# A change to a kernel

A Trainium2 kernel in Tile. Each change is traced through the code before it is run; then its result is given, and at the end why.

## The inputs

From the reference program:

~~~python
D_MODEL = 1024
BATCH = 1
SEQ = 1024
DEPTH = 2
DEC_BATCH = 1
DEC_SEQ = 256
PAST_LEN = 128
GRID_W = 64
HEAD_DIM = 64
N_Q_HEADS = 8
N_KV_HEADS = 2
Q_PER_KV = N_Q_HEADS // N_KV_HEADS
Q_WIDTH = N_Q_HEADS * HEAD_DIM
KV_WIDTH = N_KV_HEADS * HEAD_DIM
SG_GROUPS = 8
SG_GROUP_DIM = 64
SG_WIDTH = SG_GROUPS * SG_GROUP_DIM
CHUNK = 128
Q_BLOCK = 128
D_FF = 2048
CONV_W = 3
ROPE_THETA = 10000.0
EPS = 1e-6
IN_WIDTH = Q_WIDTH + 2 * KV_WIDTH + 2 * SG_WIDTH + 2 * D_MODEL
kernel_name = "hybrid_gqa_gmlp_convffn_encoder"
_drawn_inputs = setup_inputs
def setup_inputs(seed: int = 0) -> dict:
    key = jax.random.key(seed)
    ks = jax.random.split(key, 20)
    f32 = jnp.float32
    def nrm(k, shape, fan_in):
        return jax.random.normal(k, shape, f32) * (fan_in ** -0.5)
    def gain(k, shape):
        return 1.0 + 0.02 * jax.random.normal(k, shape, f32)
    return {
        "x_prompt": jax.random.normal(ks[0], (BATCH, SEQ, D_MODEL), f32),
        "x_sample": jax.random.normal(ks[1], (DEC_BATCH, DEC_SEQ, D_MODEL), f32),
        "attn_norm_g": gain(ks[2], (DEPTH, D_MODEL)),
        "w_in": nrm(ks[3], (DEPTH, D_MODEL, IN_WIDTH), D_MODEL),
        "q_norm_g": gain(ks[4], (DEPTH, HEAD_DIM)),
        "k_norm_g": gain(ks[5], (DEPTH, HEAD_DIM)),
        "sg_norm_g": gain(ks[6], (DEPTH, SG_WIDTH)),
        "sg_w": nrm(ks[7], (DEPTH, SG_GROUPS, CHUNK, CHUNK), CHUNK),
        "sg_b": gain(ks[8], (DEPTH, SG_GROUPS, CHUNK)),
        "w_branch_a": nrm(ks[9], (DEPTH, Q_WIDTH, D_MODEL), Q_WIDTH),
        "w_branch_b": nrm(ks[10], (DEPTH, SG_WIDTH, D_MODEL), SG_WIDTH),
        "w_mix_out": nrm(ks[11], (DEPTH, D_MODEL, D_MODEL), D_MODEL),
        "ffn_norm_g": gain(ks[12], (DEPTH, D_MODEL)),
        "w_up": nrm(ks[13], (DEPTH, D_MODEL, 2 * D_FF), D_MODEL),
        "conv_w": nrm(ks[14], (DEPTH, CONV_W, 2 * D_FF), CONV_W),
        "conv_b": 0.02 * jax.random.normal(ks[15], (DEPTH, 2 * D_FF), f32),
        "w_down": nrm(ks[16], (DEPTH, D_FF, D_MODEL), D_FF),
        "final_norm_g": gain(ks[17], (D_MODEL,)),
    }
def setup_inputs(seed=0):
    import zlib
    import numpy as np
    out = dict(_drawn_inputs(seed))
    spreads = {}
    factors = {'attn_norm_g': 2.934,
     'q_norm_g': 8.0,
     'k_norm_g': 8.0,
     'sg_norm_g': 5.447,
     'sg_b': 5.84,
     'ffn_norm_g': 2.788,
     'conv_b': 2.707,
     'final_norm_g': 2.871}
    for name, (base, spread) in spreads.items():
        noise = np.random.default_rng([zlib.crc32(name.encode()), seed]).standard_normal(out[name].shape)
        drawn = base * np.exp(spread * noise) if base else spread * noise
        out[name] = __import__('jax').numpy.asarray(drawn.astype(out[name].dtype))
    for name, factor in factors.items():
        out[name] = (out[name] * factor).astype(out[name].dtype)
    return out
~~~

## The kernel

This version passes the check below. Parts that the changes do not touch are left out, as marked.

~~~python
import math
from contextlib import ExitStack
import numpy as np
import concourse.bass as bass
import concourse.tile as tile
from concourse import mybir
from concourse._compat import with_exitstack
from concourse.masks import make_identity
F32 = mybir.dt.float32
F32R = mybir.dt.float32r
AF = mybir.ActivationFunctionType
ALU = mybir.AluOpType
AX = mybir.AxisListType
P = 128
D = 1024
S_P, S_S = 1024, 256
NT = S_P + S_S
DEPTH = 2
# ... lines 19 to 22 left out
EPS = 1e-6
GO = (0, 512, 1024)
GN = (512, 512, 256)
GORDER = (2, 0, 1)
# ... lines 27 to 29 left out
C_ATT, C_FFN, C_FIN, C_SG, C_CW, C_CB = 0, 16, 32, 40, 48, 48 + 192
NCV = 48 + 192 + 64
class FM:
    def __init__(self, alloc, nk, dt, name):
        self.nk, self.dt, self.name, self.alloc = nk, dt, name, alloc
        self.slots = [None, None, None]
    def per(self, g):
        return min(self.nk, 2 if g < 2 else 4)
    def make(self, g):
        if self.slots[g] is None:
            per = self.per(g)
            self.slots[g] = [
                self.alloc([P, per, GN[g]], self.dt, f"{self.name}_{g}_{i}")
                for i in range(self.nk // per)
            ]
        return self
    def slot(self, g, i):
        return self.slots[g][i]
    def ch(self, g, k):
        per = self.per(g)
        return self.slots[g][k // per][:, k % per, :]
    def tok(self, t, k):
        g = min(t // 4, 2)
        o = t * P - GO[g]
        return self.ch(g, k)[:, o : o + P]
class FMR:
    def __init__(self, hi, lo):
        self.h, self.l, self.n = hi, lo, 2 * len(hi)
    def hi(self, k):
        return self.h[k // 2][:, k % 2]
    def lo(self, k):
        return self.l[k // 2][:, k % 2]
@with_exitstack
def encoder_trunk(ctx, tc, xT, wts, sgw, sgb, cvec, qkg, rope, yT):
    nc = tc.nc
    ctx.enter_context(tc.manual_schedule())
    cpool = ctx.enter_context(tc.tile_pool(name="cpool", bufs=1))
    wpool = ctx.enter_context(tc.tile_pool(name="wpool", bufs=8))
# ... lines 68 to 71 left out
    smpool = ctx.enter_context(tc.tile_pool(name="smpool", bufs=4))
# ... lines 73 to 75 left out
    def salloc(shape, dt, name):
        return spool.tile(shape, dt, name=name, tag="s")
    def talloc(shape, dt, name):
        return tpool.tile(shape, dt, name=name, tag="t")
    def two():
        return p2.tile([P, S_P], F32, name="two", tag="two")
    def one():
# ... lines 83 to 90 stand in the diff
    nc.sync.dma_start(out=cv, in_=cvec)
    class Weights:
        def __init__(self):
            self.nst = 0
            self.nsp = 0
            self.st = {}
            self.hl = {}
        def fetch(self, upto):
            while self.nst < min(upto, DEPTH * TILES_PER_LAYER):
# ... lines 100 to 103 left out
        def split(self, engs, parts=1):
            i = self.nsp
            self.fetch(i + 1)
            st = self.st.pop(i)
            hi = wpool.tile([P, 1024], F32R, name=f"wh{i}", tag="w")
            lo = wpool.tile([P, 1024], F32R, name=f"wl{i}", tag="w")
            nc.scalar.copy(out=hi, in_=st)
            self.hl[i] = (hi, lo)
            self.nsp += 1
            n = 1024 // parts
            for j in range(parts):
                c = slice(j * n, (j + 1) * n)
                engs[i % len(engs)].tensor_tensor(
                    out=lo[:, c], in0=st[:, c], in1=hi[:, c].bitcast(F32), op=ALU.subtract
                )
                if j == parts - 1:
                    self.fetch(i + 4)
                yield
        def ensure(self, upto, engs=None):
            while self.nsp < min(upto, DEPTH * TILES_PER_LAYER):
                for _ in self.split(engs or (nc.gpsimd,)):
                    pass
        def __getitem__(self, i):
            return self.hl[i]
    W = Weights()
    both = (nc.vector, nc.gpsimd)
    def wk(i, j, n):
        hi, lo = W[i]
        return hi[:, j * n : (j + 1) * n], lo[:, j * n : (j + 1) * n]
# ... lines 133 to 138 left out
    def split_lo(out, in_, hi, eng):
        eng.tensor_tensor(out=out, in0=in_, in1=hi.bitcast(F32), op=ALU.subtract)
    def rsqrt_small(dst, src, n):
        nc.gpsimd.tensor_tensor(out=dst, in0=src, in1=nhalf[:, :n], op=ALU.pow)
    deferred = []
    def pop_deferred():
        if deferred:
            deferred.pop(0)()
    def flush_deferred():
        while deferred:
            deferred.pop(0)()
    rstd_b = cpool.tile([P, NT], F32, name="rstd_b")
    rstd_t = cpool.tile([P, 16], F32, name="rstd_t")
# ... lines 152 to 172 stand in the diff
            else:
                src = self.x.slot(2, i // 2)[:, 2 * (i % 2) : 2 * (i % 2) + 2, :]
            nc.scalar.activation(out=sq, in_=src, func=AF.Square)
            if i == 0:
# ... lines 177 to 215 stand in the diff
            n = GN[g]
            def step(i):
# ... lines 218 to 227 stand in the diff
                    in_=xs,
                )
            return [lambda i=i: step(i) for i in range(8 // per)]
    def feature_group(ps, g, wb, ahi, alo, nk):
        out = ps[0][:, GO[g] : GO[g] + GN[g]] if g < 2 else ps[1][:, : GN[2]]
        for k in range(nk):
            whi, wlo = wb(k)
            mm3(out, whi, wlo, ahi.ch(g, k), alo.ch(g, k), k == 0, k == nk - 1)
    def feature_chunk(wb, ahi, alo, nk):
        ps = (two(), one())
        for g in GORDER:
            feature_group(ps, g, wb, ahi, alo, nk)
        return ps
    def times(out, ps, in1):
        return [
            lambda: nc.vector.tensor_tensor(out=out[:, :S_P], in0=ps[0], in1=in1[:, :S_P], op=ALU.mult),
            lambda: nc.vector.tensor_tensor(
                out=out[:, S_P:], in0=ps[1][:, :S_S], in1=in1[:, S_P:], op=ALU.mult
            ),
        ]
    def run(fs):
        for f in fs:
            f()
    def token_rows(ps, t, wi, per, n):
        for k in range(8):
            token_k(ps, t, k, wi, per, n)
            yield k
    def token_k(ps, t, k, wi, per, n):
        whi, wlo = wk(wi + k // per, k % per, n)
        nc.tensor.matmul(out=ps, lhsT=hhi.tok(t, k), rhs=whi, start=(k == 0), stop=False)
        nc.tensor.matmul(out=ps, lhsT=hhi.tok(t, k), rhs=wlo, start=False, stop=False)
        nc.tensor.matmul(out=ps, lhsT=hlo.tok(t, k), rhs=whi, start=False, stop=(k == 7))
    def move_x(src, dst, xx, g, load, only=None):
        per = xx.per(g)
        for i in range(8 // per) if only is None else (only,):
            d = (src if load else dst)[i * per * P : (i + 1) * per * P, GO[g] : GO[g] + GN[g]].rearrange(
# ... lines 264 to 268 left out
                nc.sync.dma_start(out=d, in_=xx.slot(g, i))
    x = FM(salloc, 8, F32, "x0")
    hhi, hlo = FM(salloc, 8, F32R, "hh0"), FM(salloc, 8, F32R, "hl0")
    norm = Norm(x, C_ATT, hhi, hlo)
    for g in range(3):
        x.make(g)
    for i in range(4):
# ... lines 276 to 285 stand in the diff
            xs_dram = xT
        else:
            xs_dram = dpool.tile([D, NT], F32, name="xspill")
            for g in range(3):
                move_x(None, xs_dram, x, g, False)
        x = None
        sgw_t = mpool.tile([P, 1024], F32, name="sgw_t", tag="m")
# ... lines 293 to 295 left out
        W.ensure(wb0 + 4)
        vsn = [salloc([P, 2, 512], F32, f"vsn{t}") for t in range(NTILE // 2)]
        vps = {}
        def vs_mm(t, last=False):
            vps[t] = one()
            for k in token_rows(vps[t], t, wb0, 2, 512):
                if last and k % 2 == 1:
                    W.ensure(wb0 + 4 + k // 2 + 1, both)
        def vs_post(t):
            dst = vsn[t // 2][:, t % 2]
            nc.scalar.activation(
                out=dst, in_=vps.pop(t), func=AF.Gelu_apprx_tanh, scale=rstd_t[:, t : t + 1]
            )
            sq = talloc([P, 512], F32, "vsq")
            ss = smpool.tile([P, 1], F32, name="vss", tag="vss")
            nc.scalar.activation(out=sq, in_=dst, func=AF.Square, accum_out=ss)
            v = smpool.tile([P, 1], F32, name="vv", tag="vv")
            nc.vector.tensor_scalar(
                out=v, in0=ss, scalar1=1.0 / 512, scalar2=EPS, op0=ALU.mult, op1=ALU.add
            )
            r = smpool.tile([P, 1], F32, name="vr", tag="vr")
            rsqrt_small(r, v, 1)
            nc.vector.tensor_scalar_mul(dst, dst, r)
        if l == 0:
            for h in range(2):
                ps = two()
                vps[2 * h], vps[2 * h + 1] = ps[:, :512], ps[:, 512:]
            for kp in range(4):
                for t in range(4):
                    for k in (2 * kp, 2 * kp + 1):
                        token_k(vps[t], t, k, wb0, 2, 512)
            for i in range(4):
                norm.pair(1, i)
            vs_mm(4)
            norm.stat(0)
            for t in range(4):
# ... lines 332 to 366 stand in the diff
            uslo.make(g)
        def spatial(c, gu):
            gate = talloc([P, NT], F32, "gate")
            for tp in range(NTILE // 2):
                pso = one()
                for j in range(2):
                    nc.tensor.matmul(
# ... lines 374 to 377 left out
                for hf in range(2):
                    rows = slice(64 * hf, 64 * hf + 64)
                    nc.vector.scalar_tensor_tensor(
                        out=gate[rows, tp * 256 : (tp + 1) * 256].rearrange("p (t n) -> p t n", t=2),
                        in0=pso[rows].rearrange("p (t b n) -> p t b n", t=2, b=2)[:, :, hf, :],
                        scalar=cv[rows, C_SG + 4 * l + c : C_SG + 4 * l + c + 1],
                        in1=sgb_t[rows, c].unsqueeze(1).to_broadcast([64, 2, P]),
                        op0=ALU.mult, op1=ALU.add,
                    )
            nc.vector.tensor_tensor(out=gu, in0=gu, in1=gate, op=ALU.mult)
            for g in range(3):
                hi = ushi.ch(g, c)
                src = gu[:, GO[g] : GO[g] + GN[g]]
                split_hi(hi, src)
                split_lo(uslo.ch(g, c), src, hi, nc.gpsimd)
# ... lines 393 to 398 stand in the diff
            nc.scalar.activation(out=gu, in_=gu, func=AF.Gelu_apprx_tanh)
            spatial(c, gu)
        tb_d, ga_d = [], []
        base = wb0 + 8
        for c in range(8):
            gbi = base + 3 * (c // 2) + (0 if c % 2 == 0 else 2)
            wbi = base + 3 * (c // 2) + 1
            ps = feature_chunk(lambda k: wk(gbi, k, P), hhi, hlo, 8)
            if c % 2 == 0:
                W.ensure(gbi + 4)
            sg = talloc([P, NT], F32, "sgb")
            run(times(sg, ps, rstd_b))
            nc.scalar.activation(out=sg, in_=sg, func=AF.Sigmoid)
            ps = feature_chunk(lambda k: wk(wbi, (c % 2) * 4 + k, P), ushi, uslo, 4)
            if c % 2 == 1:
                W.ensure(gbi + 4)
            run(times(sg, ps, sg))
# ... lines 416 to 420 left out
        for i in range(2):
            r = mpool.tile([P, 2, 8, HD], F32, name=f"rope{i}", tag="m")
            nc.sync.dma_start(out=r, in_=rope)
            gq = talloc([P, 2, HD], F32, f"qkg{i}")
# ... lines 425 to 427 left out
            nc.vector.tensor_tensor(
                out=r, in0=r, in1=gq.unsqueeze(2).to_broadcast([P, 2, 8, HD]), op=ALU.mult
# ... lines 430 to 432 left out
        base = wb0 + 20
        for c in range(8):
            ps = feature_chunk(lambda k: wk(base + c, k, P), hhi, hlo, 8)
            W.ensure(base + c + 4)
            sg = talloc([P, NT], F32, "sga")
            run(times(sg, ps, rstd_b))
# ... lines 439 to 442 left out
        def rope1(src, nh, i, t, tmp):
            n = nh * HD
            pos = t if t < 8 else t - 8
            sq, t1 = tmp[:, 0:n], tmp[:, n : 2 * n]
            nc.scalar.activation(out=sq, in_=src, func=AF.Square, scale=rstd_t[:, t : t + 1])
            ss = smpool.tile([P, 8], F32, name="qss", tag="qss")
            r = smpool.tile([P, 8], F32, name="qr", tag="qr")
            t3 = t1.rearrange("p (h d) -> p h d", d=HD)
            nc.vector.tensor_tensor(
                out=t3, in0=src.rearrange("p (h d) -> p h d", d=HD),
                in1=rA[i][:, pos].unsqueeze(1).to_broadcast([P, nh, HD]), op=ALU.mult,
            )
            nc.vector.tensor_reduce(
                out=ss[:, :nh], in_=sq.rearrange("p (h d) -> p h d", d=HD), axis=AX.X, op=ALU.add
            )
            nc.vector.tensor_scalar(
                out=ss[:, :nh], in0=ss[:, :nh], scalar1=1.0 / HD, scalar2=EPS, op0=ALU.mult, op1=ALU.add
            )
            rsqrt_small(r[:, :nh], ss[:, :nh], nh)
            s4 = src.rearrange("p (h f b d) -> p h f b d", f=2, b=2, d=16)
            o4 = sq.rearrange("p (h f b d) -> p h f b d", f=2, b=2, d=16)
            b4 = rB[i][:, pos].rearrange("p (f b d) -> p f b d", b=2, d=16)
            for b in range(2):
                nc.vector.tensor_tensor(
                    out=o4[:, :, :, b], in0=s4[:, :, :, 1 - b],
                    in1=b4[:, :, b].unsqueeze(1).to_broadcast([P, nh, 2, 16]), op=ALU.mult,
                )
            nc.vector.tensor_tensor(out=t1, in0=t1, in1=sq, op=ALU.add)
            return t3, r[:, :nh]
        def rope2(t3, r, nh, t):
            nc.vector.scalar_tensor_tensor(
                out=t3, in0=t3, scalar=rstd_t[:, t : t + 1],
                in1=r.unsqueeze(2).to_broadcast([P, nh, HD]), op0=ALU.mult, op1=ALU.mult,
            )
        torder = (8, 9, 0, 1, 2, 3, 4, 5, 6, 7)
        qi = wb0 + 28
        kvi = qi + 4
# ... lines 480 to 489 stand in the diff
                    if last and k in (1, 3):
                        W.ensure(kvi + k // 2 + 1, both)
                yield
            def s1(self):
                tmp = talloc([P, 1280], F32, "rt")
                self.t3, self.r = rope1(self.ps, NH, 0, self.t, tmp)
            def s2(self):
# ... lines 497 to 499 left out
                split_lo(self.qq[:, :, 1], self.t3, self.qq[:, :, 0], nc.gpsimd)
            def tr(self):
                qT[self.t] = salloc([P, NH, P], F32R, f"qT{self.t}")
                pst = two()
                for h in range(NH):
                    nc.tensor.transpose(
                        pst[:, h * P : (h + 1) * P],
                        self.qq[:, h].rearrange("p a d -> p (a d)").bitcast(F32), ident,
                    )
                nc.scalar.copy(out=qT[self.t].rearrange("p h n -> p (h n)"), in_=pst)
        class KVTile:
            def __init__(self, t):
                self.t = t
            def mm(self):
                self.ps = one()
# ... lines 515 to 517 left out
            def s1(self):
                t, ps = self.t, self.ps
                rx = rstd_t[:, t : t + 1]
                v3 = ps[:, 128:256].rearrange("p (h d) -> p h d", d=HD)
                g = min(t // 4, 2)
                if kG[g] is None:
# ... lines 524 to 529 left out
                dst = vG[g][:, t % 4]
                self.tmp = talloc([P, 1280], F32, "rt")
                self.t3, self.r = rope1(ps[:, 0:128], 2, 1, t, self.tmp)
                nc.scalar.activation(out=dst[:, :, 0:HD], in_=v3, func=AF.Identity, scale=rx)
                nc.vector.scalar_tensor_tensor(
                    out=dst[:, :, HD:P], in0=v3, scalar=rx, in1=dst[:, :, 0:HD].bitcast(F32),
                    op0=ALU.mult, op1=ALU.subtract,
# ... lines 537 to 562 left out
        class Unit:
# ... lines 564 to 584 left out
            def expo(self, a):
# ... lines 586 to 592 left out
                nc.scalar.activation(
                    out=p[:, : self.nk], in_=self.ps[a][:, : self.nk], func=AF.Exp, bias=self.m[a],
                    scale=1.0, accum_out=s,
                )
                self.p[a], self.s[a] = p, s
            def scale(self, a):
# ... lines 599 to 604 left out
            def transposes(self, a):
# ... lines 606 to 616 left out
                for b in range(0, nb, 4):
# ... lines 618 to 623 left out
                    hi = self.pT[b // 4][0][:, :, a * P : (a + 1) * P]
                    lo = self.pT[b // 4][1][:, :, a * P : (a + 1) * P]
# ... lines 626 to 629 left out
            def pv(self, part):
                nb = self.nk // P
                if part == 0:
                    self.po = one()[:, :256]
                for b in range(nb * part // 2, nb * (part + 1) // 2):
# ... lines 635 to 641 left out
            def out1(self):
                ps = self.po
                self.ot = ot = smpool.tile([P, 2, P], F32, name="ot", tag="ot", bufs=2)
                nc.scalar.copy(out=ot[0:64, 0], in_=ps[64:128, 0:128])
                nc.scalar.copy(out=ot[64:128, 0], in_=ps[0:64, 128:256])
            def out2(self):
                ps, ot = self.po, self.ot
                for a in range(2):
                    rows = slice(64 * a, 64 * a + 64)
                    nc.vector.tensor_tensor(
                        out=ot[rows, 1], in0=ps[rows, a * P : (a + 1) * P], in1=ot[rows, 0], op=ALU.add
                    )
            def out3(self):
                ot = self.ot
                g = min(self.t // 4, 2)
                ohi.make(g)
                olo.make(g)
                hi = ohi.tok(self.t, self.hp)
                nc.scalar.copy(out=hi, in_=ot[:, 1])
                nc.gpsimd.tensor_tensor(
                    out=olo.tok(self.t, self.hp), in0=ot[:, 1], in1=hi.bitcast(F32), op=ALU.subtract
                )
        units = [Unit(t, hp) for t in torder for hp in range(4)]
        heads = [(u, a) for u in units for a in range(2)]
        nh = len(heads)
        def stage(f, n):
            if n < nh:
                u, a = heads[n]
                f(u, a)
        def attention_step(n):
            if n == -1:
                for i in range(2):
                    stage(Unit.scores, i)
                    stage(Unit.expo, i)
                stage(Unit.scale, 0)
# ... lines 677 to 682 stand in the diff
            if n >= 5 and n % 2 == 1:
                heads[n - 5][0].out2()
# ... lines 685 to 692 stand in the diff
        for i, job in enumerate(jobs):
            for half in job.mm():
                if i >= NTILE + 4:
                    attention_step(step)
                    step += 1
            if i >= 2:
                jobs[i - 2].tr()
# ... lines 700 to 702 left out
        hhi = hlo = None
        jobs[-1].s2()
        jobs[-2].tr()
        attention_step(step)
        jobs[-1].tr()
        jobs = None
        prep = None
        for n in range(step + 1, nh):
            attention_step(n)
            if 24 <= n < 40:
                if n % 4 == 0:
# ... lines 714 to 719 stand in the diff
        u.out2()
        u.out3()
        def last_pv():
            u = units[-1]
            u.pv(0)
            u.pv(1)
            u.out1()
            u.out2()
            u.out3()
        x = FM(salloc, 8, F32, f"xm{l}")
        gates = {}
        def load_gates(c):
            a = talloc([P, NT], F32, "ga_s")
            b = talloc([P, NT], F32, "tb_s")
# ... lines 734 to 744 left out
        def put(op, k, buf):
            for g in range(3):
                src = buf[:, GO[g] : GO[g] + GN[g]]
                split_hi(op[g].hi(k), src)
                split_lo(op[g].lo(k), src, op[g].hi(k), nc.gpsimd)
        def merge(c, tile_i, op, k, later, mid=None):
            ps = (two(), one())
            for g in (2, 0, 1):
                if g == 1 and mid is not None:
                    mid()
                feature_group(ps, g, lambda k: wk(tile_i, (c % 2) * 4 + k, P), ohi, olo, 4)
            a, b = gates.pop(c)
# ... lines 757 to 760 left out
            fs = times(a, ps, a) + [
                lambda: nc.gpsimd.tensor_tensor(out=a, in0=a, in1=b, op=ALU.add),
                fin,
            ]
            if later:
                deferred.extend(fs)
            else:
                run(fs)
        def accumulate(op, g, oc, wblock, xx):
            ps = one()[:, : GN[g]]
            n = op[g].n
            for k in range(n):
                whi, wlo = wblock(oc, k)
                mm3(ps, whi, wlo, op[g].hi(k), op[g].lo(k), k == 0, k == n - 1)
            dst = xx.ch(g, oc)
            nc.vector.tensor_tensor(out=dst, in0=dst, in1=ps, op=ALU.add)
            pop_deferred()
        def round_mid(op, tile_i, xx):
            wblock = lambda oc, k: wk(tile_i + oc // 4, (oc % 4) * 2 + k, P)
            for oc in range(8):
                for g in range(3):
                    accumulate(op, g, oc, wblock, xx)
                if oc % 4 == 3:
                    W.ensure(tile_i + oc // 4 + 4)
            flush_deferred()
        def round_last(op, tile_i, xx, nm, final=False):
            n = op[0].n
            per = 8 // n
            wblock = lambda oc, k: wk(tile_i + oc // per, (oc % per) * n + k, P)
# ... lines 790 to 813 stand in the diff
        for g in range(3):
            x.make(g)
            move_x(xs_dram, None, x, g, True)
        wi = wb0 + 34
        m0 = operand(2, "m0")
        merge(0, wi, m0, 0, False, mid=last_pv)
        load_gates(1)
        units = heads = None
        merge(1, wi, m0, 1, False)
        W.ensure(wi + 4)
        m1 = operand(2, "m1")
        merge(2, wi + 1, m1, 0, False)
        merge(3, wi + 1, m1, 1, True)
        W.ensure(wi + 5)
        round_mid(m0, wi + 2, x)
        m0 = None
        m2 = operand(4, "m2")
        for c in range(4, 8):
            merge(c, wi + 4 + (c - 4) // 2, m2, c - 4, c == 7)
            if c % 2 == 1:
                W.ensure(wi + 8 + (c - 4) // 2)
        round_mid(m1, wi + 6, x)
        kG = vG = qT = m1 = None
        hhi, hlo = FM(salloc, 8, F32R, "hhf"), FM(salloc, 8, F32R, "hlf")
        norm = Norm(x, C_FFN + 8 * l, hhi, hlo)
        round_last(m2, wi + 8, x, norm)
        wi += 12
        m2 = ohi = olo = None
        def conv(ps, j):
            raw = talloc([P, NT], F32, "raw")
            dst = talloc([P, NT], F32, "conv")
            c0 = C_CW + l * 96 + j
            w0, w1, w2 = (cv[:, c0 + 32 * i : c0 + 32 * i + 1] for i in range(3))
            bias = cv[:, C_CB + l * 32 + j : C_CB + l * 32 + j + 1]
            def tap(o, n, w, shift):
                d = dst[:, o : o + n]
                nc.vector.scalar_tensor_tensor(
                    out=d, in0=raw[:, o + shift : o + shift + n], scalar=w, in1=d,
                    op0=ALU.mult, op1=ALU.add,
                )
            return dst, times(raw, ps, rstd_b) + [
                lambda: nc.scalar.activation(out=dst, in_=raw, func=AF.Identity, scale=w1, bias=bias),
                lambda: tap(1, 511, w0, -1),
                lambda: tap(512, 512, w0, -1),
                lambda: tap(0, 512, w2, 1),
                lambda: tap(512, 511, w2, 1),
                lambda: tap(S_P + 1, S_S - 1, w0, -1),
                lambda: tap(S_P, S_S - 1, w2, 1),
            ]
        acts = {}
        gbuf = {}
        def up_g(j, ps, later):
            buf, fs = conv(ps, j)
            gbuf[j] = buf
            fs.append(lambda: nc.scalar.activation(out=buf, in_=buf, func=AF.Gelu_apprx_tanh))
            if later:
                deferred.extend(fs)
            else:
                run(fs)
        def up_v(j, ps):
            if j % 2 == 0:
                acts[j // 2] = operand(2, "act")
# ... lines 876 to 879 left out
            run(fs)
            nc.vector.tensor_tensor(out=buf, in0=buf, in1=gbuf.pop(j), op=ALU.mult)
            put(acts[j // 2], j % 2, buf)
        def up_v_last(j, ps):
            raw = talloc([P, NT], F32, "raw")
            dst = talloc([P, NT], F32, "conv")
            gt = gbuf.pop(j)
            op = acts[j // 2]
            c0 = C_CW + l * 96 + 16 + j
            w0, w1, w2 = (cv[:, c0 + 32 * i : c0 + 32 * i + 1] for i in range(3))
            bias = cv[:, C_CB + l * 32 + 16 + j : C_CB + l * 32 + 16 + j + 1]
            def part(g):
                return slice(GO[g], GO[g] + GN[g])
            def first(g):
                src = ps[0][:, part(g)] if g < 2 else ps[1][:, :S_S]
                nc.vector.tensor_tensor(out=raw[:, part(g)], in0=src, in1=rstd_b[:, part(g)], op=ALU.mult)
                nc.scalar.activation(
                    out=dst[:, part(g)], in_=raw[:, part(g)], func=AF.Identity, scale=w1, bias=bias
                )
            def tap(o, n, w, shift):
                nc.vector.scalar_tensor_tensor(
# ... lines 901 to 933 stand in the diff
        wi += 2
        for j in range(1, 16):
            ps = feature_chunk(lambda k: wk(wi, k, P), hhi, hlo, 8)
            W.ensure(wi + 4)
            wi += 1
            if j % 2 == 0:
                up_g(j, ps, True)
                round_mid(acts.pop(j // 2 - 1), wi, x)
                wi += 2
            else:
                up_g(j, ps, False)
            ps = feature_chunk(lambda k: wk(wi, k, P), hhi, hlo, 8)
            W.ensure(wi + 4)
            wi += 1
            up_v(j, ps)
        if l < DEPTH - 1:
            hhi, hlo = FM(salloc, 8, F32R, "hhn"), FM(salloc, 8, F32R, "hln")
            norm = Norm(x, C_ATT + 8 * (l + 1), hhi, hlo)
        else:
            hhi = hlo = None
            norm = Norm(x, C_FIN, None, None)
        round_last(acts.pop(7), wi, x, norm, final=l == DEPTH - 1)
def _pack_weights(w_in, wa, wb, wm, wu, wd):
    w_in = w_in.reshape(8, P, -1)
    out = []
    def cols(w, c0, n, ks):
        return w[ks, :, c0 : c0 + n].transpose(1, 0, 2).reshape(P, -1)
    def kblock(w, c0):
        return cols(w, c0, P, slice(0, 8))
    for i in range(4):
        out.append(cols(w_in, CVS, 512, slice(2 * i, 2 * i + 2)))
    for c in range(4):
        out.append(kblock(w_in, CU + c * P))
    def branch(w, c):
        w4 = w.reshape(4, P, D)
        return np.concatenate([cols(w4, (c + j) * P, P, slice(0, 4)) for j in range(2)], axis=1)
    for c in range(0, 8, 2):
        out.append(kblock(w_in, CGB + c * P))
        out.append(branch(wb, c))
# ... lines 973 to 979 left out
    def rnd(w, r):
        wr = w.reshape(-1, P, D)[2 * r : 2 * r + 2]
# ... lines 982 to 985 left out
    out.extend(rnd(wm, 0))
    out.append(branch(wa, 4))
    out.append(branch(wa, 6))
    out.extend(rnd(wm, 1))
    last = wm.reshape(8, P, 8, P)[4:].transpose(1, 2, 0, 3)
    out.extend(last[:, 2 * i : 2 * i + 2].reshape(P, 1024) for i in range(4))
    wu = wu.reshape(8, P, -1)
    for j in range(16):
        out.append(kblock(wu, j * P))
        if j >= 2 and j % 2 == 0:
            out.extend(rnd(wd, j // 2 - 1))
        out.append(kblock(wu, (16 + j) * P))
    out.extend(rnd(wd, 7))
    return np.stack(out)
def _rope_tables():
    half = HD // 2
    t = np.arange(S_P)
# ... lines 1003 to 1010 left out
def _layout(i):
# ... lines 1012 to 1028 left out
    a["cvec"] = np.ascontiguousarray(
        np.concatenate(
# ... lines 1031 to 1034 left out
            axis=1,
# ... lines 1036 to 1068 left out
~~~

## The check

Each version is built for the chip and then run in the instruction-level simulator with its race detector on. The run must end, and the outputs must be finite and agree with the reference within bounds. A version can fail by a data race, a semaphore race, a deadlock, NaN or inf, wrong values, a read of memory that it has not written, or a refusal by the build. The simulator fills memory that was never written with NaN and refuses most reads of bytes that still belong to an earlier tile. Tile gives a tile its slot at its first write; tiles of one tag take their slots in the order in which the code first writes them, while other ready work may be reordered; a deadlock over slots is found when the kernel is built.

## Change 1, to the kernel above

~~~diff
--- before.py
+++ after.py
@@ -83,8 +83,11 @@
         return p1.tile([P, 512], F32, name="one", tag="one")
     ident = cpool.tile([P, P], F32, name="ident")
     make_identity(nc, ident)
-    ones = cpool.tile([P, P], F32, name="ones")
+    ones_r = cpool.tile([P, P], F32R, name="ones_r")
+    ones = ones_r.bitcast(F32)
     nc.vector.memset(ones, 1.0)
+    warm = cpool.tile([P, 1], F32, name="warm")
+    nc.scalar.activation(out=warm, in_=ones[:, 0:1], func=AF.Identity)
     nhalf = cpool.tile([P, 16], F32, name="nhalf")
     nc.vector.memset(nhalf, -0.5)
     cv = cpool.tile([P, NCV], F32, name="cv")
@@ -152,21 +155,19 @@
     class Norm:
         def __init__(self, x, gcol, hhi, hlo):
             self.x, self.gcol, self.hhi, self.hlo = x, gcol, hhi, hlo
-            self.acc = {}
-        def pair(self, g, i, eng=None):
+            self.acc, self.diag = {}, {}
+        def parts(self, g, k):
+            self.hhi.make(g)
+            self.hlo.make(g)
+            xs, hi = self.x.ch(g, k), self.hhi.ch(g, k)
+            gk = cv[:, self.gcol + k : self.gcol + k + 1]
+            nc.scalar.activation(out=hi, in_=xs, func=AF.Identity, scale=gk)
+            nc.vector.scalar_tensor_tensor(
+                out=self.hlo.ch(g, k), in0=xs, scalar=gk, in1=hi.bitcast(F32),
+                op0=ALU.mult, op1=ALU.subtract,
+            )
+        def squares(self, g, i):
             n = GN[g]
-            eng = eng or nc.gpsimd
-            if self.hhi is not None:
-                self.hhi.make(g)
-                self.hlo.make(g)
-                for k in (2 * i, 2 * i + 1):
-                    xs, hi = self.x.ch(g, k), self.hhi.ch(g, k)
-                    gk = cv[:, self.gcol + k : self.gcol + k + 1]
-                    nc.scalar.activation(out=hi, in_=xs, func=AF.Identity, scale=gk)
-                    nc.vector.scalar_tensor_tensor(
-                        out=self.hlo.ch(g, k), in0=xs, scalar=gk, in1=hi.bitcast(F32),
-                        op0=ALU.mult, op1=ALU.subtract,
-                    )
             sq = talloc([P, 2, n], F32, f"sq{i}")
             if g < 2:
                 src = self.x.slot(g, i)
@@ -177,39 +178,54 @@
                 self.acc[g] = sq
             else:
                 acc = self.acc[g]
-                eng.tensor_tensor(out=acc, in0=acc, in1=sq, op=ALU.add)
+                nc.gpsimd.tensor_tensor(out=acc, in0=acc, in1=sq, op=ALU.add)
                 if i == 3:
-                    eng.tensor_tensor(out=acc[:, 0], in0=acc[:, 0], in1=acc[:, 1], op=ALU.add)
+                    nc.gpsimd.tensor_tensor(out=acc[:, 0], in0=acc[:, 0], in1=acc[:, 1], op=ALU.add)
+        def pair(self, g, i):
+            if self.hhi is not None:
+                self.parts(g, 2 * i)
+                self.parts(g, 2 * i + 1)
+            self.squares(g, i)
         def stat(self, g):
-            nt = GN[g] // P
+            n = GN[g]
+            nt = n // P
             acc = self.acc.pop(g)
-            ps = one()
-            for t in range(nt):
-                nc.tensor.matmul(
-                    out=ps[:, t : t + 1], lhsT=acc[:, 0, t * P : (t + 1) * P], rhs=ones[:, 0:1],
-                    start=True, stop=True,
-                )
-            v = smpool.tile([P, 4], F32, name="nv", tag="nv")
+            ps = one()[:, :n]
+            nc.tensor.matmul(out=ps, lhsT=ones, rhs=acc[:, 0], start=True, stop=True)
+            own = acc[:, 1].rearrange("p (t n) -> p t n", n=P)
+            nc.vector.tensor_tensor(
+                out=own, in0=ps.rearrange("p (t n) -> p t n", n=P),
+                in1=ident.unsqueeze(1).to_broadcast([P, nt, P]), op=ALU.mult,
+            )
+            v = smpool.tile([P, 4], F32, name="nv", tag="nv")[:, :nt]
+            nc.vector.tensor_reduce(out=v, in_=own, axis=AX.X, op=ALU.add)
             nc.vector.tensor_scalar(
-                out=v[:, :nt], in0=ps[:, :nt], scalar1=1.0 / D, scalar2=EPS,
-                op0=ALU.mult, op1=ALU.add,
-            )
-            rsqrt_small(rstd_t[:, 4 * g : 4 * g + nt], v[:, :nt], nt)
+                out=v, in0=v, scalar1=1.0 / D, scalar2=EPS, op0=ALU.mult, op1=ALU.add
+            )
+            rsqrt_small(rstd_t[:, 4 * g : 4 * g + nt], v, nt)
         def spread(self, g):
             nt = GN[g] // P
             r = rstd_t[:, 4 * g : 4 * g + nt]
-            self.diag = talloc([P, 4, P], F32, "diag")
+            r2 = smpool.tile([P, 2, 4], F32R, name="r2", tag="r2")
+            nc.vector.tensor_copy(out=r2[:, 0, :nt], in_=r)
             nc.vector.tensor_tensor(
-                out=self.diag[:, :nt], in0=ident.unsqueeze(1).to_broadcast([P, nt, P]),
-                in1=r.unsqueeze(2).to_broadcast([P, nt, P]), op=ALU.mult,
-            )
+                out=r2[:, 1, :nt], in0=r, in1=r2[:, 0, :nt].bitcast(F32), op=ALU.subtract
+            )
+            self.diag[g] = d = talloc([P, 2, nt, P], F32R, "diag")
+            for j in range(2):
+                nc.vector.tensor_tensor(
+                    out=d[:, j], in0=ident.unsqueeze(1).to_broadcast([P, nt, P]),
+                    in1=r2[:, j, :nt].bitcast(F32).unsqueeze(2).to_broadcast([P, nt, P]), op=ALU.mult,
+                )
         def bcast(self, g):
             n = GN[g]
             ps = one()[:, :n]
-            nc.tensor.matmul(
-                out=ps, lhsT=ones, rhs=self.diag[:, : n // P].rearrange("p a b -> p (a b)"),
-                start=True, stop=True,
-            )
+            d = self.diag.pop(g)
+            for j in range(2):
+                nc.tensor.matmul(
+                    out=ps, lhsT=ones_r, rhs=d[:, j].rearrange("p a b -> p (a b)"),
+                    start=(j == 0), stop=(j == 1),
+                )
             nc.scalar.copy(out=rstd_b[:, GO[g] : GO[g] + n], in_=ps)
         def finish(self, g, y):
             per = self.x.per(g)
@@ -218,10 +234,15 @@
                 xs = self.x.slot(g, i)
                 for j in range(per):
                     k = i * per + j
-                    nc.vector.scalar_tensor_tensor(
-                        out=xs[:, j], in0=xs[:, j], scalar=cv[:, self.gcol + k : self.gcol + k + 1],
-                        in1=rstd_b[:, GO[g] : GO[g] + n], op0=ALU.mult, op1=ALU.mult,
-                    )
+                    gk = cv[:, self.gcol + k : self.gcol + k + 1]
+                    rb = rstd_b[:, GO[g] : GO[g] + n]
+                    if k % 4 == 3:
+                        nc.scalar.activation(out=xs[:, j], in_=xs[:, j], func=AF.Identity, scale=gk)
+                        nc.gpsimd.tensor_tensor(out=xs[:, j], in0=xs[:, j], in1=rb, op=ALU.mult)
+                    else:
+                        nc.vector.scalar_tensor_tensor(
+                            out=xs[:, j], in0=xs[:, j], scalar=gk, in1=rb, op0=ALU.mult, op1=ALU.mult
+                        )
                 o = i * per * P
                 nc.sync.dma_start(
                     out=y[o : o + per * P, GO[g] : GO[g] + n].rearrange("(c p) n -> p c n", p=P),
@@ -276,10 +297,13 @@
         move_x(xT, None, x, 0, True, only=i)
         W.fetch(min(i + 1, 3))
     for i in range(4):
-        norm.pair(0, i, nc.vector)
+        norm.parts(0, 2 * i)
+        norm.parts(0, 2 * i + 1)
         W.ensure(i + 1, both)
     for g in (1, 2):
         move_x(xT, None, x, g, True)
+    for i in range(4):
+        norm.squares(0, i)
     for l in range(DEPTH):
         wb0 = l * TILES_PER_LAYER
         if l == 0:
@@ -332,35 +356,47 @@
                 vs_post(t)
             norm.spread(0)
             vs_mm(5)
+            vs_mm(6)
             norm.bcast(0)
             norm.stat(1)
             for i in range(4):
                 norm.pair(2, i)
-            vs_post(4)
-            vs_post(5)
+            for t in (4, 5, 6):
+                vs_post(t)
             norm.spread(1)
-            vs_mm(6)
+            vs_mm(7)
+            vs_post(7)
+            vs_mm(8)
             norm.bcast(1)
-            vs_post(6)
-            vs_mm(7)
             norm.stat(2)
-            vs_post(7)
+            vs_post(8)
             norm.spread(2)
-            vs_mm(8)
-            norm.bcast(2)
-            vs_post(8)
             vs_mm(9, True)
             vs_post(9)
+            late = [lambda: norm.bcast(2)]
         else:
-            for t in (8, 9, 0, 1, 2, 3, 4, 5, 6, 7):
+            vps[8], vps[9] = one(), one()
+            for h in range(2):
+                for t in (8, 9):
+                    for k in range(4 * h, 4 * h + 4):
+                        token_k(vps[t], t, k, wb0, 2, 512)
+            norm.stat(0)
+            vs_post(8)
+            vs_post(9)
+            for t in range(8):
                 vs_mm(t, t == 7)
+                if t == 0:
+                    norm.spread(0)
+                if t == 1:
+                    norm.bcast(2)
+                    norm.stat(1)
+                if t == 3:
+                    norm.bcast(0)
+                    norm.spread(1)
+                if t == 5:
+                    norm.bcast(1)
                 vs_post(t)
-                if t == 9:
-                    norm.stat(1)
-                if t == 0:
-                    norm.spread(1)
-                if t == 1:
-                    norm.bcast(1)
+            late = []
         ushi, uslo = FM(salloc, 4, F32R, "ush"), FM(salloc, 4, F32R, "usl")
         for g in range(3):
             ushi.make(g)
@@ -393,6 +429,8 @@
         for c in range(4):
             wi = wb0 + 4 + c
             ps = feature_chunk(lambda k: wk(wi, k, P), hhi, hlo, 8)
+            run(late)
+            late = []
             W.ensure(wi + 4)
             gu = talloc([P, NT], F32, "gu")
             run(times(gu, ps, rstd_b))
@@ -480,10 +518,20 @@
         qT = {}
         kG = [None, None, None]
         vG = [None, None, None]
+        qps = {}
         class QTile:
             def __init__(self, t):
                 self.t = t
             def mm(self):
+                if self.t == 8:
+                    qps[8], qps[9] = one(), one()
+                    for h in range(2):
+                        for t in (8, 9):
+                            for k in range(4 * h, 4 * h + 4):
+                                token_k(qps[t], t, k, qi, 2, 512)
+                if self.t >= 8:
+                    self.ps = qps.pop(self.t)
+                    return
                 self.ps = one()
                 last = self.t == torder[-1]
                 for k in token_rows(self.ps, self.t, qi, 2, 512):
@@ -677,6 +725,8 @@
                 return
             stage(Unit.scores, n + 2)
             stage(Unit.scale, n + 1)
+            if n >= 6 and n % 2 == 0:
+                heads[n - 6][0].out3()
             if n >= 3:
                 heads[n - 3][0].pv(1 - n % 2)
             stage(Unit.transposes, n)
@@ -685,8 +735,6 @@
             if n >= 4 and n % 2 == 0:
                 heads[n - 4][0].out1()
             stage(Unit.expo, n + 2)
-            if n >= 5 and n % 2 == 1:
-                heads[n - 5][0].out3()
         W.ensure(qi + 4)
         jobs = [QTile(t) for t in torder] + [KVTile(t) for t in torder]
         step = -1
@@ -714,6 +762,7 @@
                     prep = W.split((nc.gpsimd,), 2)
                 if n % 2 == 0:
                     next(prep)
+        units[-3].out3()
         u = units[-2]
         u.pv(1)
         u.out1()
@@ -790,24 +839,27 @@
             W.ensure(tile_i + n)
             order = (0, 1, 2) if final else GORDER
             for gi, g in enumerate(order):
+                p = order[gi - 1] if gi else None
                 for oc in range(8):
                     accumulate(op, g, oc, wblock, xx)
-                    if gi > 0 and oc == 3:
-                        nm.stat(order[gi - 1])
+                    if final and gi and oc == 2:
+                        nm.stat(p)
+                        nm.spread(p)
+                    if final and gi and oc == 4:
+                        nm.bcast(p)
+                        deferred.extend(nm.finish(p, yT))
+                    if not final and gi == 1 and oc == 4:
+                        nm.stat(p)
                     if oc % 2 == 1:
                         nm.pair(g, oc // 2)
-                    if gi > 0 and oc == 5:
-                        nm.spread(order[gi - 1])
-                    if gi > 0 and oc == 7:
-                        nm.bcast(order[gi - 1])
-                        if final:
-                            deferred.extend(nm.finish(order[gi - 1], yT))
+                    if not final and gi == 2 and oc == 1:
+                        nm.spread(order[0])
                     if gi == 2 and oc % per == per - 1:
                         W.ensure(tile_i + 4 + oc // per + 1, both)
+            flush_deferred()
             if final:
                 nm.stat(2)
                 nm.spread(2)
-                flush_deferred()
                 nm.bcast(2)
                 run(nm.finish(2, yT))
         load_gates(0)
@@ -901,33 +953,46 @@
                     out=dst[:, o : o + n], in0=raw[:, o + shift : o + shift + n], scalar=w,
                     in1=dst[:, o : o + n], op0=ALU.mult, op1=ALU.add,
                 )
-            def finish(g):
+            def finish(g, eng):
                 d = dst[:, part(g)]
-                nc.vector.tensor_tensor(out=d, in0=d, in1=gt[:, part(g)], op=ALU.mult)
+                eng.tensor_tensor(out=d, in0=d, in1=gt[:, part(g)], op=ALU.mult)
                 split_hi(op[g].hi(j % 2), d)
-                split_lo(op[g].lo(j % 2), d, op[g].hi(j % 2), nc.vector if g == 0 else nc.gpsimd)
+                split_lo(op[g].lo(j % 2), d, op[g].hi(j % 2), eng)
+            def taps1():
+                d = dst[:, 512:S_P]
+                nc.gpsimd.scalar_tensor_tensor(
+                    out=d, in0=raw[:, 511 : S_P - 1], scalar=w0, in1=d, op0=ALU.mult, op1=ALU.add
+                )
+                d = dst[:, 512 : S_P - 1]
+                nc.gpsimd.scalar_tensor_tensor(
+                    out=d, in0=raw[:, 513:S_P], scalar=w2, in1=d, op0=ALU.mult, op1=ALU.add
+                )
             first(2)
             tap(S_P + 1, S_S - 1, w0, -1)
             tap(S_P, S_S - 1, w2, 1)
-            finish(2)
-            first(0)
-            tap(1, 511, w0, -1)
-            tap(0, 511, w2, 1)
-            first(1)
-            tap(511, 1, w2, 1)
-            finish(0)
-            tap(512, 512, w0, -1)
-            tap(512, 511, w2, 1)
-            finish(1)
+            finish(2, nc.vector)
+            deferred.extend([
+                lambda: first(0),
+                lambda: tap(1, 511, w0, -1),
+                lambda: tap(0, 511, w2, 1),
+                lambda: (first(1), tap(511, 1, w2, 1)),
+                lambda: (finish(0, nc.vector), taps1()),
+                lambda: finish(1, nc.gpsimd),
+            ])
         psg, psv = (two(), one()), (two(), one())
         for g in GORDER:
             feature_group(psg, g, lambda k: wk(wi, k, P), hhi, hlo, 8)
-            if g == 0:
-                norm.stat(1)
+            if g == 2:
+                norm.bcast(2)
+                norm.stat(0)
+                norm.spread(0)
+            elif g == 1:
+                norm.bcast(1)
             feature_group(psv, g, lambda k: wk(wi + 1, k, P), hhi, hlo, 8)
             if g == 0:
+                norm.bcast(0)
+                norm.stat(1)
                 norm.spread(1)
-                norm.bcast(1)
         up_g(0, psg, False)
         up_v(0, psv)
         W.ensure(wi + 2 + 3)
~~~

### Trace

**Step 1. Hunks in order.**
- Setup: `ones` becomes a bitcast of the F32R tile `ones_r`; `warm` is added.
- `Norm`: `pair` splits into `parts` and `squares`. `stat` becomes one fp32 matmul plus a masked multiply into `acc[:, 1]` and a reduce. `spread` makes an F32R hi/lo `diag`, tag "t". `bcast` uses two matmuls.
- `finish`: every fourth chunk moves to ScalarE and GpSimd.
- Prologue: the group 0 squares come later.
- Layer start: `vs_mm`, `stat`, `spread` and `bcast` are reordered, and a `late` list is added.
- `QTile.mm`: tiles 8 and 9 are interleaved in two "one" tiles.
- Attention: `out3` moves one step later, with one extra call at the end.
- `round_last`: statistics are moved and an unconditional flush is added.
- `up_v_last`: most of the work goes into `deferred`, and two taps go to GpSimd.
- FFN start: `bcast` and `stat` sit between the groups.

**Step 2. `ones_r` and `warm`.** `nc.vector.memset(ones, 1.0)` writes the same bytes that `lhsT=ones_r` reads, and 1.0 is exact at any mantissa width. `warm` reads `ones[:, 0:1]` after the memset. The Trainium skill does not say whether a builder demands a rounding producer for F32R, so no failure can be drawn from the printed lines.

**Step 3. `stat` arithmetic.** For g=0, `ps` is [128, 512], exactly one 2 KiB bank. Every row holds the column sums. Multiplying by `ident` keeps entry (p, t*128+p), and the X reduction gives `v[p, t]`, the sum of squares of token t*128+p. For g=2, n=256 and nt=2. Is `acc[:, 1]` free? Its last reader is the `i == 3` add on GpSimd, earlier in the code, so the overwrite is a tracked dependency. The VectorE multiply takes one PSUM input and one SBUF input, which the PSUM page allows.

**Step 4. `spread` and `bcast`.** `r2[:, 0]` is the rounded value and `r2[:, 1]` the remainder. `d` is [P, 2, nt, P], 4096 bytes at nt=4, below the 5120 bytes of an NT-wide "t" tile. The accumulation is start at j=0 and stop at j=1 in one bank, both operands F32R. `self.diag` is keyed by g, so two may be live without clobbering each other.

**Step 5. Layer 0 PSUM.** At `bcast(0)` the tiles for t=4, 5 and 6 are unevacuated, because their `vs_post` needs `stat(1)`. That makes four "one" tiles live at once. The old code had two waiting plus one, so three were certain. Two simultaneous "two" tiles take four of the eight banks, leaving up to four. The count for `p1` is on left-out lines; four fits exactly and nothing printed contradicts it. After `spread(1)`, `vs_post(7)` releases before `vs_mm(8)`.

**Step 6. `late` and layer 1.** `run(late)` precedes `times(gu, ps, rstd_b)`, so group 2 of `rstd_b` is written before its reader. In layer 1, `round_last` has done `stat(2)` and `spread(2)`. Then `stat(0)` precedes `vs_post(0)`, `stat(1)` at t=1 precedes `vs_post(4)`, and the three `bcast` calls fall at t=1, 3 and 5. All bytes have a writer.

**Step 7. `QTile.mm`.** At t=8 both tiles are filled, k from 0 to 7 each, in separate banks, so one start flag does not clear the other's bits. The function still contains `yield`, so it is a generator giving no trip for t=8 and 9. Those are jobs 0 and 1, where no attention step is due.

**Step 8. `out3`.** Unit 0: `out1` at n=4, `out2` at n=5, `out3` at n=6. At n=6 it precedes `out1` of unit 1, so two "ot" buffers suffice. There are 80 heads. At n=78 `out3` serves head 72, unit 36. At n=79 `out2` serves head 74, unit 37. `units[-3].out3()` is unit 37, so none is lost.

**Step 9. `finish` and FFN start.** Chunks 3 and 7 scale on ScalarE, then multiply on GpSimd with both operands in SBUF; the store follows in the same step. At FFN start `bcast(2)` uses the `diag` of `round_last`, and all three `bcast` calls precede `up_g(0, psg, False)`.

**Step 10. `up_v_last`, the deferred list.** Of the `finish` calls, only `finish(2, nc.vector)` runs at once. Six closures wait; the fifth holds `finish(0, nc.vector)`, the sixth `finish(1, nc.gpsimd)`. These are the writers of `op[0].hi(j % 2)` and `op[1].hi(j % 2)`, and of the `lo` halves. The next consumer is `round_last(acts.pop(7), ...)`, so this is j=15 and j % 2 = 1. Does each write precede its matmul? `accumulate` calls `pop_deferred()` after its matmuls, one closure per call.

**Step 11. Layer 0 order.** `order` is `GORDER`, (2, 0, 1). The eight group 2 accumulates read only `op[2]`, already written. They pop all six closures by oc=5, so groups 0 and 1 are ready. This case closes.

**Step 12. Layer 1 order.** The unchanged line `order = (0, 1, 2) if final else GORDER` puts group 0 first. At gi=0, oc=0 the matmuls read `op[0].hi(1)` and `op[0].lo(1)`. No closure has yet been popped. `finish(0, ...)` comes out only after the fifth accumulate, so oc=0 to 4 read it early. Between the last `up_v` and this read, no printed call pops a closure, `W.ensure` included; the added `flush_deferred()` stands after the loop. The tile is [P, 2, n]: half 0 was written at j=14, giving the slot, and half 1 has no earlier writer. Tile takes dependencies from the order of the code, so no semaphore makes the read wait for a later write. The bytes are unwritten or an earlier tile's.

**Step 13. Does `up_v_last` run in layer 1?** Its call is in the four left-out lines of `up_v`. Nothing in its body depends on the layer beyond `l * 96` and `l * 32`, which index both. A layer condition there cannot be excluded.

**Step 14. Remaining places.** `taps1` touches columns 512 to 1023 after `first(1)` and before `finish(1)`. The Trainium skill does not say whether GpSimd lacks `scalar_tensor_tensor`; its operands are all in SBUF.

**Step 15. Forecast.** The one fault found in printed lines is Step 12: the last round starts with group 0 while the writes of `op[0]`'s second half are still queued. It is met on every schedule if the call is taken in the last layer. A refusal over F32R or the GpSimd operation is only possible. The expected failure is a read of bytes the tile has not written.

Verdict before the run: it reads memory that it has not written, or goes out of bounds (chance of passing: 27 in 100).

### Result

The version was refused by the build.

~~~text
ValueError: I-12875: Engine Pool is invalid for TensorScalarPtr instruction. Must be DVE. A scalar_tensor_tensor runs only on the Vector engine (DVE), and the compiler refuses the program. Use nc.vector.scalar_tensor_tensor
  line 826, in accumulate: pop_deferred()
  line 149, in pop_deferred: deferred.pop(0)()
  line 979, in <lambda>: lambda: (finish(0, nc.vector), taps1()),
  line 963, in taps1: nc.gpsimd.scalar_tensor_tensor(
~~~

## Trying a fix

Error I-12875 rejects TensorScalarPtr on Pool. Line 826 pops a closure, line 149 calls it, line 979 runs `taps1`, and line 963 issues its first `nc.gpsimd.scalar_tensor_tensor`. The added `taps1` sets this off; its second call has the same fault. Steps 14 and 15 left the refusal open. Both taps need VectorE, while their place in the deferred list can stay. The refusal likely hides Step 12: with `order` (0, 1, 2) the last round reads `op[0].hi(1)` and `op[0].lo(1)` before `finish(0, nc.vector)` is popped from the fifth closure. A repair must emit those writes first. A flush before the final loop does so and leaves the group order and layer 0's deferral intact; that the last layer calls `up_v_last` rests on left-out lines.

~~~diff
--- before.py
+++ after.py
@@ -839,4 +839,6 @@
             W.ensure(tile_i + n)
             order = (0, 1, 2) if final else GORDER
+            if final:
+                flush_deferred()
             for gi, g in enumerate(order):
                 p = order[gi - 1] if gi else None
@@ -961,9 +963,9 @@
             def taps1():
                 d = dst[:, 512:S_P]
-                nc.gpsimd.scalar_tensor_tensor(
+                nc.vector.scalar_tensor_tensor(
                     out=d, in0=raw[:, 511 : S_P - 1], scalar=w0, in1=d, op0=ALU.mult, op1=ALU.add
                 )
                 d = dst[:, 512 : S_P - 1]
-                nc.gpsimd.scalar_tensor_tensor(
+                nc.vector.scalar_tensor_tensor(
                     out=d, in0=raw[:, 513:S_P], scalar=w2, in1=d, op0=ALU.mult, op1=ALU.add
                 )
~~~

Both taps use the engine that the message demands, with unchanged operands, and the final flush writes every operand half before group 0 reads it. No tile is added. In layer 0, `raw`, `dst` and `gt` stay live beside two `sq` tiles at oc=3, so five "t" slots may be needed; that count is left out. The build got past the F32R lines up to `taps1`, but a later refusal, slot deadlocks and numerical faults remain possible. Passing is somewhat more likely than not. Chance of passing: 68 in 100.

The patched version deadlocked.

~~~text
DeadlockException: Deadlock detected!
Tile st98_13089 (needed by I-13090, InstDMACopy from kernel.py::104) is waiting for a slot of tag 'st' of pool 'stpool' (bufs=3); all of that tag's slots are held by st95_12602, st96_12705, st97_12797.
Tile sq1_12861 (needed by I-12862, InstActivation from kernel.py::176) is waiting for a slot of tag 't' of pool 'tpool' (bufs=4); all of that tag's slots are held by conv_12708, conv_12800, raw_12799, sq0_12835.
If the tiles on a line above must be live at the same time, raise bufs= for their tag or give some of them another tag.
  line 1128, in kernel: with _tile.TileContext(nc) as tc:
~~~

### A second try, on top of the first

The engine refusal is gone; a fault that it hid now shows. `tpool` has bufs=4, held by `gt` (conv_12708), `dst` (conv_12800), `raw_12799` and `sq0_12835`. Only layer 0 defers past the new flush. Its group 2 pops four closures by oc=3, then `pair` emits the Square into `sq1`. Of six closures, the fifth has the last reads of `raw`, and the sixth those of `gt` and `dst`, so `sq1` waits for later instructions; `finish(0)` must also pass the blocked ScalarE. The `st98` wait is likely a consequence, since the next weight copies also follow on ScalarE. The added `deferred.extend` sets this off. A repair must emit all last reads before `sq1`. Grouping the same calls into four closures does so without enlarging a pool whose space is unprinted.

~~~diff
--- before.py
+++ after.py
@@ -976,9 +976,7 @@
             deferred.extend([
                 lambda: first(0),
-                lambda: tap(1, 511, w0, -1),
-                lambda: tap(0, 511, w2, 1),
+                lambda: (tap(1, 511, w0, -1), tap(0, 511, w2, 1)),
                 lambda: (first(1), tap(511, 1, w2, 1)),
-                lambda: (finish(0, nc.vector), taps1()),
-                lambda: finish(1, nc.gpsimd),
+                lambda: (finish(0, nc.vector), taps1(), finish(1, nc.gpsimd)),
             ])
         psg, psv = (two(), one()), (two(), one())
~~~

At oc=1, `raw`, `dst`, `gt` and `sq0` fill exactly four slots. The fourth pop at oc=3 emits every remaining use before `sq1`, so its wait points only backwards. Call order and arithmetic stay the same. Recounting the later rounds and the start of layer 1 gives at most four live "t" tiles. What remains is a slot wait on a left-out line, a race or a numerical fault that the build failures hid. Chance of passing: 80 in 100.

The patched version passed the check.

The pass confirms that VectorE taps and four closures clear the refusal and the slot wait; the patched version was not run on a chip. The patch cures both. It gives up the GpSimd taps and the last layer's deferral; group 0 there does not need `finish(1, nc.gpsimd)`. No run tested that flush alone, and its case rests on left-out lines of `up_v`. That `finish(0)` passes ScalarE rests on the left-out body of `split_hi`. The second try asked for more than `sq1` needs when it said that a repair must emit all last reads before it: one freed slot is enough for `sq1`, for example that of `raw`.

## Why change 1 failed

The deciding rule, that a `scalar_tensor_tensor` runs only on VectorE, comes from the build message. Before the change, the VectorE `tap` ran both taps inside `up_v_last`.

The second fault is one of slots: under `tc.manual_schedule()`, a tile's first write must not wait on a slot whose last use stands later in the code when the engine that waits, or one that waits on it, must also run that use. The old `up_v_last` emitted all uses of `raw`, `dst` and `gt` before `round_last` wrote any square. The deferred list spread them across those writes.

On a chip. The build refuses this version, so no program exists and nothing reaches a chip.

The trace in hindsight. Step 14 asked whether GpSimd has `scalar_tensor_tensor` but left it, after noting only where the operands lie. The printed hint was that in the kernel before the change each printed `scalar_tensor_tensor` sits on `nc.vector`. Step 15 then called a refusal "only possible" and ranked a simulated read above it, though a refusal comes at build time.

Step 11 closed layer 0 on the readiness of the operands alone. It did not count the "t" slots that `raw`, `dst` and `gt` keep while `pair` writes its squares, and the first try's run deadlocked there. The pool's size stood on a left-out line, so the printed code could show the risk but not settle it.

Step 12's order holds on the printed lines, but no run showed its fault: the first try already carried the flush. Step 13 left the call in layer 1 open, which does not matter for the refusal.

To carry over. When a change moves an instruction to another engine, check that the engine accepts that very instruction, not only that its operands lie in memory it can reach. When a change defers work, also count the slots that its tiles keep until the last deferred use.
